# A change to a kernel

A Trainium2 kernel in raw Bass. Each change is traced through the code before it is run; then its result is given, and at the end why.

## The inputs

From the reference program:

~~~python
D_MODEL = 1024
BATCH = 1
SEQ = 512
DEPTH = 1
CHUNK = 64
N_PREV_CHUNKS = 8
BAND_CHUNKS = N_PREV_CHUNKS + 1
N_HEADS = 16
HEAD_DIM = 64
D_ATTN = N_HEADS * HEAD_DIM
D_CONV = D_MODEL
CONV_WIDTH = 3
MAX_REL = 256
D_FF = 4 * D_MODEL
N_BRANCHES = 2
EPS = 1e-6
NEG_INF = -1e30
Q_BLOCK = 128
SB_WIDTH = D_MODEL // 2
SB_HEAD_DIM = 64
SB_HEADS = SB_WIDTH // SB_HEAD_DIM
ML_WIDTH = D_MODEL - SB_WIDTH
ML_HEADS = 4
ML_HEAD_DIM = ML_WIDTH // ML_HEADS
MIX_WIDTH = SB_WIDTH + ML_WIDTH
CONV_WIDTH_2 = 4
IN_SIZES = (SB_WIDTH, SB_WIDTH, SB_WIDTH, 2 * ML_WIDTH, ML_WIDTH, ML_WIDTH, ML_HEADS, ML_HEADS)
IN_WIDTH = 3 * SB_WIDTH + 4 * ML_WIDTH + 2 * ML_HEADS
PEER_HEADS = 8
PEER_NKEYS = 128
PEER_EXPERTS = PEER_NKEYS * PEER_NKEYS
PEER_TOPK = 16
PEER_QDIM = 256
PEER_HALF = PEER_QDIM // 2
PEER_TOKEN_BLOCK = 128
N_MOD = 6
_drawn_inputs = setup_inputs
def setup_inputs(seed=0):
    out = dict(first_inputs(seed))
    for name, value in second_inputs(seed + 1).items():
        if name != "x":
            out[name + "_2"] = value
    return out
def setup_inputs(seed=0):
    import zlib
    import numpy as np
    out = dict(_drawn_inputs(seed))
    spreads = {}
    factors = {'q_norm_g': 7.044,
     'k_norm_g': 8.0,
     'conv_b': 3.798,
     'b_gate': 7.142,
     'g_norm1_2': 7.891,
     'b_igate_2': 64.0,
     'b_fgate_2': 3.47,
     'g_q_sb_2': 8.0,
     'g_k_sb_2': 8.0,
     'g_out_sb_2': 45.507,
     'g_out_ml_2': 29.055,
     'g_norm2_2': 12.988}
    for name, (base, spread) in spreads.items():
        noise = np.random.default_rng([zlib.crc32(name.encode()), seed]).standard_normal(out[name].shape)
        drawn = base * np.exp(spread * noise) if base else spread * noise
        out[name] = __import__('jax').numpy.asarray(drawn.astype(out[name].dtype))
    for name, factor in factors.items():
        out[name] = (out[name] * factor).astype(out[name].dtype)
    return out
~~~

## The kernel

This version passes the check below. Parts that the changes do not touch are left out, as marked.

~~~python
from contextlib import ExitStack
import concourse.bass as bass
from concourse import mybir
F32 = mybir.dt.float32
U32 = mybir.dt.uint32
ACT = mybir.ActivationFunctionType
ALU = mybir.AluOpType
AX = mybir.AxisListType
S, D, P = 512, 1024, 128
T, HALVES, TT = 256, 2, 2
KT = D // P
EPS = 1e-6
# ... lines 13 to 15 left out
NH2, HD2 = 8, 64
NML, HDML = 4, 128
SBW = NH2 * HD2
# ... lines 19 to 23 left out
VROW = NML * (HDML + 1)
E = 2 * (VROW - NML * HDML) / T
# ... lines 26 to 102 left out
ENTRIES = []
for _g, (_s0, _s1) in enumerate(GROUPS):
    ENTRIES += range(_s0, _s1)
# ... lines 106 to 112 stand in the diff
for _p, _e in enumerate(ENTRIES):
    _r = _p % NUV0 if _p < CHANGE else (_p - CHANGE + NUV0) % NUV1
    _fills[_r] += 1
# ... lines 116 to 135 left out
def build(nc, a, out):
    ctx = ExitStack()
    with ctx:
        def sb(name, shape, dt=F32):
            return ctx.enter_context(nc.sbuf_tensor(name, shape, dt))
        def sem(name):
            return ctx.enter_context(nc.semaphore(name))
        reg = sb("reg", [P, NUNIT * T])
        ring = sb("ring", [P, NRING, KT, BW])
        uv0 = sb("uv0", [P, NUV0, 2 * D])
# ... lines 146 to 153 left out
        after = sb("after", [P, 2 * P])
        iota16 = sb("iota16", [P, 16])
        singles = sb("singles", [P, 3])
        epsc, unused, q_gain = singles[:, 0:1], singles[:, 1:2], singles[:, 2:3]
        scr = sb("scr", [P, 4, T])
        rstd = sb("rstd", [P, T])
        spare = sb("spare", [P, 4, T])
        toep = sb("toep", [P, 2, 512])
        hroot = sb("hroot", [P, T])
# ... lines 163 to 169 left out
        mod = sb("mod", [P, 48])
# ... lines 171 to 176 left out
        mean_ml = ml_cols[:, 2, :].rearrange("p (e t) -> p e t", t=TT)
        mean_sb = sb("mean_sb", [P, 2 * TT * 4])
# ... lines 179 to 195 left out
        PS = ctx.enter_context(nc.psum_tensor("PS", [P, 8, 512], F32))
# ... lines 197 to 208 left out
        H = units(8, 8)
# ... lines 210 to 226 left out
        half_square = [rstd, hroot]
# ... lines 228 to 242 left out
        UV = [uv0[:, r, :] for r in range(NUV0)] + [ringf[:, r * 2 * D:(r + 1) * 2 * D] for r in range(NRING)]
# ... lines 244 to 263 left out
        def col(name, k=0):
            return par[:, COLS[name] + k:COLS[name] + k + 1]
        w_loaded = [sem(f"w_loaded{r}") for r in range(NRING)]
# ... lines 267 to 274 stand in the diff
        toep_loaded = [sem("toep_loaded0"), sem("toep_loaded1")]
        corner = sem("corner")
        rel_loaded, rel_turned, rel_stored, q_turned = (sem(n) for n in (
            "rel_loaded", "rel_turned", "rel_stored", "q_turned"))
        s_mm, s_max, s_exp, s_rinv, s_norm, p_xpose, p_copy, pv_mm, y_done = (sem(n) for n in (
            "s_mm", "s_max", "s_exp", "s_rinv", "s_norm", "p_xpose", "p_copy", "pv_mm", "y_done"))
        merge_a, merged_done, relu_sq = sem("merge_a"), sem("merged_done"), sem("relu_sq")
        silu_done, ada_acc, ada_mm, mod_done, gain_done = (sem(n) for n in (
            "silu_done", "ada_acc", "ada_mm", "mod_done", "gain_done"))
        conv2, tanh_qk, silu_qk, om_tanh, om_done, kv_stored, kv_loaded = (sem(n) for n in (
            "conv2", "tanh_qk", "silu_qk", "om_tanh", "om_done", "kv_stored", "kv_loaded"))
        gate_mm, gate_act, gate_row, b_xpose, b_copy, ones_col = (sem(n) for n in (
            "gate_mm", "gate_act", "gate_row", "b_xpose", "b_copy", "ones_col"))
        neg_done, z_mm, z_in, sb_ln, sb_sp, r_mm, sb_arg, sb_exp, y_mm, y2_copy = (sem(n) for n in (
            "neg_done", "z_mm", "z_in", "sb_ln", "sb_sp", "r_mm", "sb_arg", "sb_exp", "y_mm", "y2_copy"))
        ml_qk, ml_bc, ml_arg, ml_exp, ml_p, ml_mm, ml_abs, ml_max, ml_rec, ml_y, ml_sq = (sem(n) for n in (
            "ml_qk", "ml_bc", "ml_arg", "ml_exp", "ml_p", "ml_mm", "ml_abs", "ml_max", "ml_rec", "ml_y", "ml_sq"))
        y2_sq, y2_sum, mix_root, mix_rec, mix_norm, mix_xpose, mix_sb, mix_ml = (sem(n) for n in (
            "y2_sq", "y2_sum", "mix_root", "mix_rec", "mix_norm", "mix_xpose", "mix_sb", "mix_ml"))
        sub_loaded, sc_mm, sc_done, top_done, tok_xpose, tok_copy, x_stored = (sem(n) for n in (
            "sub_loaded", "sc_mm", "sc_done", "top_done", "tok_xpose", "tok_copy", "x_stored"))
        cand_done, best_done, gate_arg, gate_exp, gate_inv, gated, picked, routed = (sem(n) for n in (
            "cand_done", "best_done", "gate_arg", "gate_exp", "gate_inv", "gated", "picked", "routed"))
        dot_done, gelu_done, coef_done, diag_done, moe_mm, acc_done, fin_a, fin_b, stored = (sem(n) for n in (
            "dot_done", "gelu_done", "coef_done", "diag_done", "moe_mm", "acc_done", "fin_a", "fin_b", "stored"))
        stored_last = sem("stored_last")
        uv_in = [sem(f"uv_in{r}") for r in range(NUV1)]
# ... lines 302 to 307 left out
        def rms_bank(a_):
            return 6 if a_ == 4 else 4
# ... lines 310 to 399 left out
        def _(gp):
            gp.memset(ones_d[:, :], 1.0 / D).then_inc(consts, 1)
            gp.memset(epsc[:, :], EPS).then_inc(consts, 1)
# ... lines 403 to 458 left out
        def _(pe):
# ... lines 460 to 477 left out
            def weights_block(n, moving, token_major=False, first=True, last=True, fresh=None, single=False, steps=True,
                              ready=None):
                pe.wait_ge(w_loaded[n % NRING], 16 * (n // NRING + 1))
                for t in range(2):
                    if first and LANE_NO[n][t]:
                        pe.wait_ge(evac[LANE[n][t]], LANE_NO[n][t])
                    for k in range(KT):
                        if fresh is not None and t == 0:
                            pe.wait_ge(h_done, fresh + k + 1)
# ... lines 487 to 510 left out
            def h(k):
                return H[:, k, :]
            def rms(a_):
                for k in range(KT):
                    pe.wait_ge(rms_sq, KT * a_ + k + 1)
                    pe.matmul(PS[:, 4, 0:T], ones_d[:, :], scr[:, k % 4, :], start=k == 0, stop=k == KT - 1)\
                        .then_inc(rms_mm, 1)
            def rms_sum(a_, k):
                pe.wait_ge(rms_sq, KT * a_ + k + 1)
                pe.matmul(PS[:, rms_bank(a_), 0:T], ones_d[:, :], scr[:, k % 4, :], start=k == 0, stop=k == KT - 1)\
                    .then_inc(rms_mm, 1)
            def residual_blocks(kind, a_, moving, ready=None):
                j = 0
                for i in range(4):
                    for _ in weights_block(NO[1, kind, i], moving, ready=ready if i == 0 else None):
                        if j >= 3:
                            rms_sum(a_, j - 3)
                        j += 1
                for k in (5, 6, 7):
                    rms_sum(a_, k)
            def head_means(hf, which, j):
                at = NQK * hf + 8 * which + 2 * j
                if j == 0 and which:
                    pe.wait_ge(rt_done, 3 * hf + which)
                pe.wait_ge(sq_done, at + 2)
                for odd in range(2):
                    pe.matmul(PS[64 * odd:64 * odd + 64, 5, 0:T], half_sel[:, 6 - 2 * j:70 - 2 * j],
                              scr[:, 2 * (j % 2) + odd, :], start=j == 0, stop=j == 3, **LAX).then_inc(ms_done, 1)
            def head_spreads(hf, which, j):
                if j == 0:
                    pe.wait_ge(rr_done, 3 * hf + which + 1)
                else:
                    pe.wait_ge(hn_done, NQK * hf + 8 * which + 2 * j)
                for odd in range(2):
                    o = 64 * odd
                    pe.matmul(PS[:, spread_bank(odd), 0:T], spread[o:o + 64, 2 * j:2 * j + 2, :].rearrange("p a b -> p (a b)"),
                              hroot[o:o + 64, :], start=True, stop=True, **LAX).then_inc(hb_done, 1)
            def attention(hf):
                k_, v = K[hf], V[hf]
# ... lines 550 to 616 left out
            def mixers(hf):
                _, _, ab = sb_bufs(hf)
                base, mb, nkt, R0 = NH2 * hf, NML * hf, 2 * hf + 2, 1024
                def logits(c):
                    o = HD2 * (c % 2)
# ... lines 622 to 625 left out
                    for kt in range(nkt):
                        at, qs = causal(hf, kt)
                        k_ = KS0[o:o + HD2, c // 2, kt * P:(kt + 1) * P] if hf and kt < 2 else \
                            KS[o:o + HD2, c // 2, (kt - 2 * hf) * P:(kt - 2 * hf + 1) * P]
                        mm = pe.matmul(PSF[:, at], k_, QS[o:o + HD2, c // 2, qs], start=kt % 2 == 0, stop=True, **LAX)
                    mm.then_inc(z_mm, 1)
                def sums(c):
                    a_ = ab[c % 3]
# ... lines 634 to 636 left out
                    for kt in range(nkt):
                        at, qs = causal(hf, kt)
                        mm = pe.matmul(PSF[:, R0 + at.start:R0 + at.stop], tri[:, :], a_[:, at],
                                       start=kt % 2 == 0, stop=True, **LAX)
                        for k2 in range(kt + 1, nkt):
                            at2, qs2 = causal(hf, k2)
                            mm = pe.matmul(PSF[:, R0 + at.start + qs2.start - qs.start:R0 + at.stop], ones_1[:, 0:P],
                                           a_[:, at2], start=False, stop=True, **LAX)
                    mm.then_inc(r_mm, 1)
                def values(c):
# ... lines 647 to 653 left out
                    for tt in range(TT):
                        c0 = P * tt + HD2 * (c % 2)
                        for kt in range(2 * hf + tt + 1):
                            vv = VS0[:, kt, :] if hf and kt < 2 else VS[:, kt - 2 * hf, :]
                            mm = pe.matmul(PS[:, 4, c0:c0 + HD2], ab[c % 3][:, causal_block(hf, kt, tt)],
                                           vv[:, c * HD2:(c + 1) * HD2], start=kt == 0, stop=kt == 2 * hf + tt, **LAX)
# ... lines 660 to 678 left out
                def ml_values(e):
# ... lines 680 to 686 left out
                    for tt in range(TT):
                        for kt in range(2 * hf + tt + 1):
                            vv = VL0[:, kt, :] if hf and kt < 2 else VL[:, kt - 2 * hf, :]
                            mm = pe.matmul(PS[:, 5, T * tt:T * tt + HDML + 1], wts[:, causal_block(hf, kt, tt)],
                                           vv[:, e * (HDML + 1):(e + 1) * (HDML + 1)],
# ... lines 692 to 747 left out
            def half(hf):
# ... lines 749 to 754 left out
                for which, kind in ((0, K1), (1, V1)):
                    for i in range(4):
                        for t in weights_block(NO[hf, kind, i], h, token_major=kind == V1):
                            j = 2 * i + t
                            if j == 0:
                                head_means(hf, which, 3)
                            elif kind == K1 and t == 0:
                                head_means(hf, 1, i - 1)
                            if 3 <= j < 7:
                                head_spreads(hf, which, j - 3)
# ... lines 765 to 814 left out
                for k in range(KT):
                    for g in range(2):
                        mm = pe.matmul(PS[32 * g:32 * g + NML, 7, 0:T], w_if[:, k, g * NML:(g + 1) * NML], H[:, k, :],
# ... lines 818 to 873 left out
                for g in range(8):
                    src, tt, part = H if g < 4 else X[hf], g % 4 // 2, g % 2
# ... lines 876 to 881 left out
                if hf == 0:
                    for g in range(2):
                        pe.wait_ge(tok_copy, 7 + g)
                        for j in range(4):
                            k = 40 + 4 * g + j
                            mm = pe.matmul(PS[:, 4 + g, j * P:(j + 1) * P], mod[:, k:k + 1].broadcast_to([P, P]),
# ... lines 888 to 896 left out
        def _(act):
            def expert_steps():
                for g in range(NG + 1):
                    if g:
                        act.wait_ge(coef_done, g)
                        for s in range(*GROUPS[g - 1]):
                            if on_pe(s):
# ... lines 904 to 906 left out
                                act.activation(diag[:, n % 4, :], ident[:, :], ACT.Copy, scale=coef[:, s % 16:s % 16 + 1])\
# ... lines 908 to 918 left out
            def gate_exps(item):
                act.wait_ge(gate_arg, item + 1)
                act.activation(soft_e[:, :], soft_e[:, :], ACT.Exp, accum_out=soft_sum[:, 0:1]).then_inc(gate_exp, 1)
# ... lines 922 to 935 left out
            def ready_for(func):
                act.activation(unused[:, :], epsc[:, :], func)
            def ready_for_soft():
                act.preload_act_table_set("natural_log_exp_and_others")
            def rms_square(a_, src, k):
                if k >= 4:
                    act.wait_ge(rms_mm, KT * a_ + k - 3)
# ... lines 943 to 956 stand in the diff
                            rms_square(a_, X[1], 2 * (i // per) + t)
# ... lines 958 to 973 stand in the diff
                    for t in range(2):
                        m = m0 + 2 * i + t
                        tile_wait(act, n, t)
# ... lines 977 to 984 left out
                    tick(hf, kind, i)
            def head_root(hf, which):
                at = NQK * hf + 8 * which
# ... lines 988 to 994 stand in the diff
                    for t in range(2):
                        j = 2 * i + t
                        tile_wait(act, n, t)
# ... lines 998 to 1008 left out
            def attention(hf):
                base = 2 * NH1 * hf
                def exps(i):
# ... lines 1012 to 1015 left out
                    act.activation(PROB[:, i % 4, 0:w], PROB[:, i % 4, 0:w], ACT.Exp, bias=negmax[:, i % 4:i % 4 + 1],
                                   scale=-1.0, accum_out=rowsum[:, i % 4:i % 4 + 1]).then_inc(s_exp, 1)
                def normalise(i):
                    w = (2 * hf + i % TT + 1) * P
                    act.wait_ge(s_rinv, base + i + 1)
                    act.activation(PROB[:, i % 4, 0:w], PROB[:, i % 4, 0:w], ACT.Copy, scale=rinv[:, i % 4:i % 4 + 1])\
# ... lines 1022 to 1031 left out
                def fill_tile(j):
                    kind, i, t = FILL1[j // 8], j % 8 // 2, j % 2
                    n = NO[hf, kind, i]
                    if kind != CP:
                        tile_wait(act, n, t)
                        dst, b = (GCM, 8) if kind == GC else (GA_[hf], 0)
                        act.activation(dst[:, j % 8, :], out_tile(n, t), ACT.Tanh, bias=half_b[:, b + j % 8:b + j % 8 + 1],
                                       scale=0.5).then_inc(evac_sem(n, t), 1)
# ... lines 1040 to 1060 left out
            def half(hf):
                act.wait_ge(rms_mm, KT * (4 * hf + 1))
# ... lines 1063 to 1069 left out
                ready_for(ACT.Exp)
# ... lines 1071 to 1091 left out
                            settle()
                    tick(hf, UP, i)
                if hf:
                    residual_squares(DN, 6)
# ... lines 1096 to 1101 stand in the diff
                        .then_inc(tanh_qk, 1)
                head_squares(hf, Q2, NQK * hf + 16, QS)
                head_squares(hf, K2, NQK * hf + 20, KS)
# ... lines 1105 to 1107 left out
                ready_for_soft()
                act.activation(row_a, row_a, ACT.Exp, scale=-1.0).then_inc(gate_act, 1)
                act.wait_ge(gate_act, 3 * hf + 2)
                act.activation(row_a, row_a, ACT.Ln, bias=ones_1[0:NML, 0:1]).then_inc(gate_act, 1)
# ... lines 1112 to 1127 left out
                ready_for_soft()
                def soft(c):
                    a_ = ab[c % 3]
# ... lines 1131 to 1133 left out
                    act.activation(a_, zb[c % 2], ACT.Abs).then_inc(sb_ln, 1)
                    act.wait_ge(sb_ln, 3 * (base + c) + 1)
                    act.activation(a_, a_, ACT.Exp, scale=-1.0).then_inc(sb_ln, 1)
                    act.wait_ge(sb_ln, 3 * (base + c) + 2)
                    act.activation(a_, a_, ACT.Ln, bias=ones_1[:, 0:1]).then_inc(sb_ln, 1)
# ... lines 1139 to 1143 left out
                def ml_exps(e):
                    act.wait_ge(ml_arg, 8 * hf + nkt * (e + 1))
                    act.activation(wts[:, 0:ncausal(hf)], wts[:, 0:ncausal(hf)], ACT.Exp).then_inc(ml_exp, 1)
# ... lines 1147 to 1152 left out
                def ml_abs_of(e):
                    act.wait_ge(ml_mm, mb + e + 1)
                    act.activation(den[:, e, :], PS[:, 5, :].rearrange("p (t x) -> p t x", x=T)[:, :, HDML], ACT.Abs)\
                        .then_inc(ml_abs, 1)
                def ml_scale(e):
                    act.wait_ge(ml_rec, mb + e + 1)
                    for tt in range(TT):
                        act.activation(mixed_tok(hf, 4 + e, tt), PS[:, 5, T * tt:T * tt + HDML], ACT.Copy,
                                       scale=den[:, e, tt:tt + 1]).then_inc(ml_y, 1)
                    for tt in range(TT):
# ... lines 1163 to 1165 left out
                        act.activation((scr, spare)[tt][:, 3, P:T], mixed_tok(hf, 4 + e, tt), ACT.Square,
                                       accum_out=mean_ml[:, e, tt:tt + 1]).then_inc(ml_sq, 1)
# ... lines 1168 to 1170 left out
                ready_for_soft()
# ... lines 1172 to 1176 left out
                ready_for_soft()
# ... lines 1178 to 1182 left out
                act.activation(em_cols[:, :, :], PS[:, 5, TT * NML:2 * TT * NML].rearrange("p (t h) -> p t h", h=NML), ACT.Exp,
                               scale=-1.0).then_inc(b_copy, 1)
                for c in range(NH2):
                    act.wait_ge(sb_arg, base + c + 1)
                    act.activation(ab[c % 3], zb[c % 2], ACT.Exp).then_inc(sb_exp, 1)
# ... lines 1188 to 1199 left out
                    if kind == VM:
                        dst = VL[:, t, :].rearrange("p (e x) -> p e x", x=HDML + 1)[:, 2 * i:2 * i + 2, 0:HDML]
                        act.activation(dst, out_tile(n, t).rearrange("p (e x) -> p e x", x=HDML), ACT.Copy)\
# ... lines 1203 to 1210 left out
                    if c >= 6:
                        for j in ((0, 1, 2), (3,))[c - 6]:
                            evac_wait(act, NO[hf, OM, j // 2], j % 2)
# ... lines 1214 to 1227 stand in the diff
                if hf:
                    residual_squares(WO2, 7)
# ... lines 1230 to 1235 stand in the diff
                                   PS[:, 4 + m % 2, 0:T].rearrange("p (t n) -> p t n", n=NK),
                                   ACT.Copy).then_inc(sc_done, 1)
                if hf == 0:
                    act.wait_ge(kv_stored, 16)
                for m in range(16):
# ... lines 1241 to 1253 left out
                    else:
                        settle()
                    if (hf, m) == (0, 7):
# ... lines 1257 to 1263 stand in the diff
                    if g < 8:
                        dst = (H2 if g < 4 else XSTAGE)[hf][:, g % 4 // 2, 512 * (g % 2):512 * (g % 2) + 512]
                    else:
# ... lines 1267 to 1280 left out
        def _(dve):
# ... lines 1282 to 1294 left out
            def routing(item):
# ... lines 1296 to 1302 left out
                dve.tensor_tensor(cand.rearrange("p (i j) -> p i j", j=TOPK), side_v[0].unsqueeze(2).broadcast_to(square),
                                  side_v[1].unsqueeze(1).broadcast_to(square), ALU.add).then_inc(cand_done, 1)
# ... lines 1305 to 1327 left out
                dve.tensor_reduce(picks[:, :, :].rearrange("p s k -> p (s k)"), oh, AX.X, ALU.add).then_inc(picked, 1)
                dve.wait_ge(picked, 5 * item + 5)
                dve.scalar_tensor_tensor(experts[:, 16 * it:16 * it + 16], picks[:, 0, :], float(NK), picks[:, 1, :],
                                         ALU.mult, ALU.add).then_inc(routed, 1)
            def gate_weights(item):
                it = item % 16
                dve.wait_ge(gate_exp, item + 1)
                dve.reciprocal(soft_sum[:, 1:2], soft_sum[:, 0:1]).then_inc(gate_inv, 1)
# ... lines 1336 to 1338 left out
            def dot_products(g):
# ... lines 1340 to 1342 left out
                for s in range(s0, s1):
                    u = UV[BUF[s]][:, 0:D]
                    dve.wait_ge(uv_in[BUF[s]], 16 * TIMES[s])
                    dve.tensor_tensor_reduce(out=u, in0=u, in1=H2[s // 256][:, s // NSLOT % 2, :], scale=1.0, scalar=0.0,
                                             op0=ALU.mult, op1=ALU.add, accum_out=dots[:, s % 16:s % 16 + 1])\
# ... lines 1348 to 1358 left out
            def accumulate(g):
                dve.wait_ge(coef_done, g + 1)
                for s in range(*GROUPS[g]):
                    if not on_pe(s):
# ... lines 1363 to 1370 left out
                        else:
                            dve.wait_ge(acc_done, n)
                            dve.scalar_tensor_tensor(acc[:, :], v, c, acc[:, :], ALU.mult, ALU.add).then_inc(acc_done, 1)
            def finish(t):
# ... lines 1375 to 1379 left out
                if shared:
                    dve.tensor_tensor(acc[:, :], PS[:, 6:8, :].rearrange("p b n -> p (b n)"), acc[:, :], ALU.add)\
# ... lines 1382 to 1386 left out
                dve.tensor_tensor(x, x, acc[:, :], ALU.add).then_inc(fin_b, 1)
            def merge_last():
                dve.wait_ge(moe_mm, PE_NO[NS])
                dve.wait_ge(acc_done, NS - 2 - PE_NO[NS - 2])
                dve.tensor_tensor(acc[:, :], PS[:, 6:8, :].rearrange("p b n -> p (b n)"), acc[:, :], ALU.add).then_inc(fin_a, 1)
            def finish_last():
# ... lines 1393 to 1395 left out
                for half_row in range(2):
# ... lines 1397 to 1399 left out
                    dve.tensor_tensor(x[:, cols], x[:, cols], acc[:, cols], ALU.add).then_inc(fin_b, 1)
# ... lines 1401 to 1428 left out
                for _ in range(TICKS[n]):
                    next(experts_dve)
            def only_ticks(hf, *kinds):
# ... lines 1432 to 1457 stand in the diff
                                         ALU.mult, ALU.mult).then_inc(hn_done, 1)
            def attention(hf):
                base = 2 * NH1 * hf
                def biased(i):
# ... lines 1462 to 1467 left out
                    dve.tensor_tensor_reduce(out=PROB[:, i % 4, 0:w], in0=PS[:, i % 3, 0:w],
                                             in1=toep[:, hd % 2, w - 1::-1], scale=1.0, scalar=-NEG,
                                             op0=ALU.add, op1=ALU.min, accum_out=negmax[:, i % 4:i % 4 + 1])\
                        .then_inc(s_max, 1)
                def inverse(i):
# ... lines 1473 to 1475 left out
                    dve.reciprocal(rinv[:, i % 4:i % 4 + 1], rowsum[:, i % 4:i % 4 + 1]).then_inc(s_rinv, 1)
# ... lines 1477 to 1479 left out
                def fill_tile(j):
                    kind, i, t = FILL1[j // 8], j % 8 // 2, j % 2
                    n = NO[hf, kind, i]
                    if kind == CP:
                        tile_wait(dve, n, t)
                        evac_wait(dve, NO[hf, GC, i], t)
                        dve.scalar_tensor_tensor(GCM[:, j % 8, :], GCM[:, j % 8, :], 1.0, out_tile(n, t),
                                                 ALU.add, ALU.mult).then_inc(evac_sem(n, t), 1)
# ... lines 1488 to 1505 left out
            def half(hf):
# ... lines 1507 to 1510 left out
                def modulation(kind):
                    for _, i in zip(range(N_ADA[kind]), ada):
# ... lines 1513 to 1515 left out
                        for k in range(1, KT):
                            dve.wait_ge(ada_acc, KT * i + k)
                            dve.scalar_tensor_tensor(ac, ring[:, n % NRING, k, :], silu_c[:, k:k + 1], ac, ALU.mult, ALU.add)\
                                .then_inc(ada_acc, 1)
                def mod_part(g):
                    c0, c1 = ((0, 2 * ADA_EARLY), (2 * ADA_EARLY, 48))[g]
                    dve.wait_ge(ada_mm, c1)
                    dve.tensor_tensor(mod[:, c0:c1], PS[:, 5, c0:c1], par[:, COLS["b_ada"] + c0:COLS["b_ada"] + c1], ALU.add)\
# ... lines 1524 to 1526 left out
                    dve.scalar_tensor_tensor(gs[:, g, :], mod[:, 24 * g + 8:24 * g + 16], 1.0, par[:, gain:gain + 8],
                                             ALU.add, ALU.mult).then_inc(gain_done, 1)
# ... lines 1529 to 1534 left out
                if hf == 0:
                    dve.wait_ge(rel_loaded, 16)
                    dve.tensor_scalar(REL, REL, -1.0, None, ALU.mult).then_inc(rel_turned, 1)
                    dve.tensor_scalar(q_gain[:, :], col("q_g"), -HD1 ** -0.5, None, ALU.mult).then_inc(q_turned, 1)
# ... lines 1539 to 1546 stand in the diff
                                head_scale(hf, which, j - 3, 1, tiles[:, 2 * j - 5, :], gain)
                        tick(hf, kind, i)
                        modulation(kind)
                if hf == 0:
# ... lines 1551 to 1572 left out
                for i in range(4):
                    n = NO[hf, BG, i]
                    for t in range(2):
# ... lines 1576 to 1580 left out
                        dve.tensor_scalar(c, UC[:, j, 2:T + 2], col("conv_w", 16 + j), col("conv_b", j), ALU.mult, ALU.add)\
                            .then_inc(conv_a, 1)
                        dve.wait_ge(conv_a, 2 * at + 1)
                        dve.scalar_tensor_tensor(c, UC[:, j, 1:T + 1], col("conv_w", 8 + j), c, ALU.mult, ALU.add)\
                            .then_inc(conv_a, 1)
                        dve.wait_ge(conv_a, 2 * at + 2)
                        dve.scalar_tensor_tensor(c, UC[:, j, 0:T], col("conv_w", j), c, ALU.mult, ALU.add).then_inc(conv_b, 1)
# ... lines 1588 to 1592 left out
                for i in range(4):
                    n = NO[hf, AP_, i]
                    for t in range(2):
# ... lines 1596 to 1599 left out
                        dve.scalar_tensor_tensor(tmp[:, j % 2, :], GA_[hf][:, j, :], 1.0, out_tile(n, t), ALU.add, ALU.mult)\
                            .then_inc(evac_sem(n, t), 1)
                        evac_wait(dve, n, t)
                        dve.tensor_tensor(GCM[:, j, :], GCM[:, j, :], tmp[:, j % 2, :], ALU.add).then_inc(merged_done, 1)
                    tick(hf, AP_, i)
                for i in range(4):
                    n = NO[hf, WO, i]
                    for t in range(2):
                        tile_wait(dve, n, t)
# ... lines 1609 to 1615 stand in the diff
                    for t in range(2):
                        k = 2 * (i // 4) + t
                        tile_wait(dve, n, t)
                        dve.tensor_tensor(x[:, k, :], out_tile(n, t), x[:, k, :], ALU.add).then_inc(evac_sem(n, t), 1)
                for i in range(16):
                    tick(hf, UP, i)
                    if (hf, i) == (0, 2):
                        mod_part(0)
                for i in range(16):
# ... lines 1625 to 1631 stand in the diff
                if hf == 0:
                    dve.memset(QKR[:, :, 0:3], 0.0).then_inc(carried, 1)
                else:
                    dve.tensor_copy(QKR[:, :, 0:3], qcarry[:, :, :]).then_inc(carried, 1)
                dve.wait_ge(carried, 8 if hf else 3)
                def conv(j):
# ... lines 1638 to 1643 left out
                    for back in (1, 2, 3):
                        dve.wait_ge(conv2, at + back)
                        dve.scalar_tensor_tensor(c, QKR[:, j, 3 - back:T + 3 - back], col("conv_w_2", 8 * (3 - back) + j), c,
                                                 ALU.mult, ALU.add).then_inc(conv2, 1)
                def silu(j):
                    dve.wait_ge(tanh_qk, 8 * hf + j + 1)
                    dst = (QM[hf] if j < 4 else KM)[:, j % 4, :]
                    dve.scalar_tensor_tensor(dst, dst, 1.0, tmp[:, j % 2, :], ALU.add, ALU.mult).then_inc(silu_qk, 1)
                dve.memset(VL.rearrange("p t (e x) -> p t e x", x=HDML + 1)[:, :, :, HDML], 1.0).then_inc(ones_col, 1)
                only_ticks(hf, Q2, K2)
                for g, row in enumerate((row_b, row_f)):
                    dve.wait_ge(gate_mm, 2 * hf + g + 1)
                    dve.tensor_scalar(row, PS[32 * g:32 * g + NML, 7, 0:T],
                                      par[32 * g:32 * g + NML, COLS["b_i"] + g:COLS["b_i"] + g + 1], None, ALU.add).then_inc(gate_row, 1)
                at = 8 * hf
                def gate_rows(part):
                    if part == 0:
# ... lines 1661 to 1664 left out
                        dve.tensor_tensor_scan(row_a, ones_1[0:NML, :], row_f, carry[:, 0:1] if hf else 0.0,
                                               ALU.mult, ALU.add).then_inc(gate_row, 1)
# ... lines 1667 to 1672 left out
                    if part == 2:
                        dve.wait_ge(gate_row, at + 6)
                        dve.tensor_tensor(row_f, row_a, row_c, ALU.add).then_inc(gate_row, 1)
# ... lines 1676 to 1690 left out
                def qk_scale(m):
                    head_scale(hf, 2, m // 2, m % 2, (QS if m < 4 else KS)[:, m % 4, :], col("q_g_2" if m < 4 else "k_g_2"))
                for j in range(8):
# ... lines 1694 to 1701 stand in the diff
                    else:
                        gate_rows(j)
                    if j == 3:
# ... lines 1705 to 1711 left out
                def logits_in(c):
# ... lines 1713 to 1715 left out
                    dve.scalar_tensor_tensor(zb[c % 2], PSF[:, 0:ncol], HD2 ** -0.5, neg, ALU.mult, ALU.add).then_inc(z_in, 1)
                def softplus(c):
                    dve.wait_ge(sb_ln, 3 * (base + c) + 3)
                    dve.scalar_tensor_tensor(ab[c % 3], zb[c % 2], 0.0, ab[c % 3], ALU.max, ALU.add).then_inc(sb_sp, 1)
                def ml_weights(e):
# ... lines 1721 to 1725 left out
                    for kt in range(nkt):
                        at_, qs = causal(hf, kt)
                        mask = neg[:, at_] if kt < 2 * hf else after[:, 0:at_.stop - at_.start]
                        dve.scalar_tensor_tensor(wts[:, at_], PS[:, 7, qs], b_cols[:, kt, e:e + 1], mask,
                                                 ALU.add, ALU.add).then_inc(ml_arg, 1)
                def ml_product(e):
                    dve.wait_ge(ml_exp, mb + e + 1)
                    dve.wait_ge(ml_qk, mb + e + 1)
                    dve.scalar_tensor_tensor(wts[:, 0:ncol], PSF[:, 0:ncol], 0.25 * HDML ** -0.5, wts[:, 0:ncol],
                                             ALU.mult, ALU.mult).then_inc(ml_p, 1)
                def ml_inverse(e):
# ... lines 1737 to 1740 left out
                    dve.reciprocal(den[:, e, :], den[:, e, :]).then_inc(ml_rec, 1)
                def pair_sums(pair):
                    dve.wait_ge(y2_copy, 4 * hf + pair + 1)
                    dve.tensor_reduce(mean_sb[:, 4 * pair:4 * pair + 4], half_square[pair % 2][:, :].rearrange("p (n d) -> p n d", d=HD2),
                                      AX.X, ALU.add).then_inc(y2_sum, 1)
# ... lines 1746 to 1750 left out
                for c in range(NH2):
# ... lines 1752 to 1763 left out
                    if c % 2:
                        tick(hf, VM if c < 4 else OM, c // 2 % 2)
                        ml_product(c // 2)
# ... lines 1767 to 1774 stand in the diff
                    y = mixed(hf, m).rearrange("p (n d) -> p n d", d=HD2)
                    dve.tensor_tensor(y, y, mean_sb[:, 4 * m:4 * m + 4].unsqueeze(2).broadcast_to([P, 4, HD2]), ALU.mult)\
                        .then_inc(mix_norm, 1)
# ... lines 1778 to 1785 stand in the diff
                    dve.tensor_tensor(y, y, mean_ml[:, e, :].unsqueeze(2).broadcast_to([P, TT, HDML]), ALU.mult)\
                        .then_inc(mix_norm, 1)
                for e in range(NML):
# ... lines 1789 to 1792 left out
                for i in range(4):
                    n = NO[hf, WO2, i]
                    for t in range(2):
                        j = 2 * i + t
                        tile_wait(dve, n, t)
# ... lines 1798 to 1804 stand in the diff
                        dve.wait_ge(sc_done, m + 1)
                        for tt in range(TT):
                            top_list(0, 16 * tt + m, TT * m + tt)
                    if m % 2 == 0:
                        tick(hf, PQ, m // 2)
                    if (hf, m) == (0, 5):
                        dve.wait_ge(top_done, 5 * 4)
                        routing(0)
# ... lines 1813 to 1826 stand in the diff
            assert ticked == [n for n in range(NB) if SEQ[n][1] != ADA]
            dve.wait_ge(tok_copy, 18)
            dve.wait_ge(sc_done, 32)
            for _ in experts_dve:
                pass
def kernel(**inputs):
# ... lines 1833 to 1839 stand in the diff
    def lay_block(kind, i):
        name, c0 = WHERE[kind]
        r0 = 0
# ... lines 1843 to 1877 left out
~~~

## The check

Each version is built for the chip and then run in the instruction-level simulator with its race detector on. The run must end, and the outputs must be finite and agree with the reference within bounds. A version can fail by a data race, a semaphore race, a deadlock, NaN or inf, wrong values, a read of memory that it has not written, or a refusal by the build. The simulator fills memory that was never written with NaN and refuses most reads of bytes that still belong to an earlier tile.

## Change 1, to the kernel above

~~~diff
--- before.py
+++ after.py
@@ -106,7 +106,7 @@
     if _g - 1 in END_GROUP:
         ENTRIES.append(-1 - END_GROUP.index(_g - 1))
 ENTRIES.append(-4)
-NUV0, NUV1, WIDE = 6, 16, 204
+NUV0, NUV1, WIDE = 7, 17, 204
 CHANGE = ENTRIES.index(WIDE)
 BUF, TIMES, BEFORE = {}, {}, {}
 _fills, _held = [0] * NUV1, [None] * NUV1
@@ -267,8 +267,8 @@
         tile_done = sem("tile_done")
         evac = [sem(f"evac{t}") for t in range(6)]
         x_loaded, par_loaded, w_if_loaded, consts = (sem(n) for n in ("x_loaded", "par_loaded", "w_if_loaded", "consts"))
-        rms_sq, rms_mm, rms_sqrt, rms_rec, h_pre, h_done = (sem(n) for n in (
-            "rms_sq", "rms_mm", "rms_sqrt", "rms_rec", "h_pre", "h_done"))
+        rms_sq, rms_mm, rms_ln, rms_rec, h_pre, h_done = (sem(n) for n in (
+            "rms_sq", "rms_mm", "rms_ln", "rms_rec", "h_pre", "h_done"))
         sq_done, ms_done, rt_done, rr_done, hb_done, hn_done = (sem(n) for n in (
             "sq_done", "ms_done", "rt_done", "rr_done", "hb_done", "hn_done"))
         halved, carried, conv_a, conv_b = sem("halved"), sem("carried"), sem("conv_a"), sem("conv_b")
@@ -943,14 +943,22 @@
                 act.activation(scr[:, k % 4, :], src[:, k, :], ACT.Square).then_inc(rms_sq, 1)
             def rms_root(a_):
                 act.wait_ge(rms_mm, KT * (a_ + 1))
-                act.wait_ge(h_done, KT * a_)
-                act.activation(rstd[:, :], PS[:, rms_bank(a_), 0:T], ACT.Sqrt, bias=epsc[:, :]).then_inc(rms_sqrt, 1)
+                if a_:
+                    act.wait_ge(h_done, KT * a_)
+                act.activation(rstd[:, :], PS[:, rms_bank(a_), 0:T], ACT.Ln, bias=epsc[:, :]).then_inc(rms_ln, 1)
+                act.wait_ge(rms_ln, a_ + 1)
+                act.activation(rstd[:, :], rstd[:, :], ACT.Exp, scale=-0.5).then_inc(rms_rec, 1)
+            def rms_shift(a_, g):
+                n0 = KT * (2 * (a_ // 4) + g)
+                for k in range(KT):
+                    act.wait_ge(h_pre, n0 + k + 1)
+                    act.activation(H[:, k, :], H[:, k, :], ACT.Identity, bias=mod[:, 24 * g + k:24 * g + k + 1]).then_inc(h_done, 1)
             def residual_squares(kind, a_):
                 per, last = COUNT[kind] // 4, COUNT[kind] - 1
                 for i in range(COUNT[kind]):
                     settle()
                     if i == last:
-                        ready_for(ACT.Sqrt)
+                        ready_for_soft()
                     if i % per == per - 1:
                         for t in range(2):
                             evac_wait(act, NO[1, kind, i], t)
@@ -958,16 +966,13 @@
                     tick(1, kind, i)
                 rms_root(a_)
             def rms_squares(a_, src, ready):
-                ready_for(ACT.Sqrt)
+                ready_for_soft()
                 for k in range(KT):
                     if k >= 4:
                         act.wait_ge(rms_mm, KT * a_ + k - 3)
                     ready(k)
                     act.activation(scr[:, k % 4, :], src[:, k, :], ACT.Square).then_inc(rms_sq, 1)
-                act.wait_ge(rms_mm, KT * (a_ + 1))
-                if a_:
-                    act.wait_ge(h_done, KT * a_)
-                act.activation(rstd[:, :], PS[:, 4, 0:T], ACT.Sqrt, bias=epsc[:, :]).then_inc(rms_sqrt, 1)
+                rms_root(a_)
             def head_squares(hf, kind, m0, raw, root=None):
                 for i in range(COUNT[kind]):
                     n = NO[hf, kind, i]
@@ -988,7 +993,9 @@
                 act.wait_ge(ms_done, at + 8)
                 if at:
                     act.wait_ge(hb_done, at)
-                act.activation(hroot[:, :], PS[:, 5, 0:T], ACT.Sqrt, bias=epsc[:, :]).then_inc(rt_done, 1)
+                act.activation(hroot[:, :], PS[:, 5, 0:T], ACT.Ln, bias=epsc[:, :]).then_inc(rt_done, 1)
+                act.wait_ge(rt_done, 3 * hf + which + 1)
+                act.activation(hroot[:, :], hroot[:, :], ACT.Exp, scale=-0.5).then_inc(rr_done, 1)
             def evacuate(hf, kind, dst, func=ACT.Copy, root=None, **kw):
                 for i in range(COUNT[kind]):
                     n = NO[hf, kind, i]
@@ -1096,6 +1103,7 @@
                 else:
                     only_ticks(hf, DN)
                     rms_squares(2, X[0], lambda k: evac_wait(act, NO[0, DN, 4 * (k // 2) + 3], k % 2))
+                rms_shift(4 * hf + 2, 0)
                 def tanh_half(j):
                     act.wait_ge(conv2, 4 * (8 * hf + j) + 4)
                     act.activation((QM[hf] if j < 4 else KM)[:, j % 4, :], tmp[:, j % 2, :], ACT.Tanh, scale=0.5)\
@@ -1214,14 +1222,18 @@
                             act.activation(OMT[:, j, :], OMT[:, j, :], ACT.Tanh, scale=0.5).then_inc(om_tanh, 1)
                     elif hf:
                         ready_for_soft()
-                ready_for(ACT.Sqrt)
+                ready_for_soft()
                 pair_copy(3)
                 act.wait_ge(y2_sum, 4 * (hf + 1))
-                act.activation(mean_sb[:, :], mean_sb[:, :], ACT.Sqrt, bias=epsc[:, :], scale=1.0 / HD2).then_inc(mix_root, 1)
+                act.activation(mean_sb[:, :], mean_sb[:, :], ACT.Ln, bias=epsc[:, :], scale=1.0 / HD2).then_inc(mix_root, 1)
+                act.wait_ge(mix_root, 2 * hf + 1)
+                act.activation(mean_sb[:, :], mean_sb[:, :], ACT.Exp, scale=-0.5).then_inc(mix_rec, 1)
                 ml_abs_of(NML - 1)
                 ml_scale(NML - 1)
                 act.wait_ge(ml_sq, 2 * NML * (hf + 1))
-                act.activation(mean_ml[:, :, :], mean_ml[:, :, :], ACT.Sqrt, bias=epsc[:, :], scale=1.0 / HDML).then_inc(mix_root, 1)
+                act.activation(mean_ml[:, :, :], mean_ml[:, :, :], ACT.Ln, bias=epsc[:, :], scale=1.0 / HDML).then_inc(mix_root, 1)
+                act.wait_ge(mix_root, 2 * hf + 2)
+                act.activation(mean_ml[:, :, :], mean_ml[:, :, :], ACT.Exp, scale=-0.5).then_inc(mix_rec, 1)
                 for m in range(4):
                     act.wait_ge(mix_xpose, 8 * hf + 2 * (m // 2) + 2)
                     act.activation(mixed(hf, m), mixed_bank(m), ACT.Copy, scale=col("g_out_sb", m)).then_inc(mix_sb, 1)
@@ -1230,6 +1242,7 @@
                 else:
                     only_ticks(hf, WO2)
                     rms_squares(3, X[0], lambda k: evac_wait(act, NO[0, WO2, k // 2], k % 2))
+                rms_shift(4 * hf + 3, 1)
                 def score_copy(m):
                     act.wait_ge(sc_mm, 16 * hf + m + 1)
                     act.activation(SCORES.rearrange("p (t m) n -> p t m n", m=16)[:, :, m, :],
@@ -1257,7 +1270,7 @@
                         gate_exps(0)
                 score_copy(15)
                 if hf == 0:
-                    ready_for(ACT.Sqrt)
+                    ready_for_soft()
                     rms_root(4)
                 for g in range(8 if hf else 10):
                     act.wait_ge(tok_xpose, 10 * hf + g + 1)
@@ -1432,26 +1445,16 @@
                 for kind in kinds:
                     for i in range(COUNT[kind]):
                         tick(hf, kind, i)
-            def rms_inverse(a_):
-                dve.wait_ge(rms_sqrt, a_ + 1)
-                dve.reciprocal(rstd[:, :], rstd[:, :]).then_inc(rms_rec, 1)
             def rms_scale(a_, src, gain):
                 dve.wait_ge(rms_rec, a_ + 1)
                 for k in range(KT):
                     dve.scalar_tensor_tensor(H[:, k, :], src[:, k, :], gain(k), rstd[:, :], ALU.mult, ALU.mult)\
                         .then_inc(h_done, 1)
             def rms_modulate(a_, g, src):
-                n0 = KT * (2 * (a_ // 4) + g)
                 dve.wait_ge(rms_rec, a_ + 1)
                 for k in range(KT):
                     dve.scalar_tensor_tensor(H[:, k, :], src[:, k, :], gs[:, g, k:k + 1], rstd[:, :],
                                              ALU.mult, ALU.mult).then_inc(h_pre, 1)
-                    dve.wait_ge(h_pre, n0 + k + 1)
-                    dve.tensor_scalar(H[:, k, :], H[:, k, :], mod[:, 24 * g + k:24 * g + k + 1], None, ALU.add)\
-                        .then_inc(h_done, 1)
-            def head_inverse(hf, which):
-                dve.wait_ge(rt_done, 3 * hf + which + 1)
-                dve.reciprocal(hroot[:, :], hroot[:, :]).then_inc(rr_done, 1)
             def head_scale(hf, which, j, odd, tile, gain):
                 dve.wait_ge(hb_done, NQK * hf + 8 * which + 2 * j + 2)
                 dve.scalar_tensor_tensor(tile, tile, gain, PS[:, spread_bank(odd), 0:T],
@@ -1539,8 +1542,6 @@
                     dve.wait_ge(q_turned, 1)
                 for which, kind, tiles, gain in ((0, K1, Q, q_gain[:, 0:1]), (1, V1, K[hf], col("k_g"))):
                     for i in range(4):
-                        if i == 1:
-                            head_inverse(hf, which)
                         for j in (2 * i, 2 * i + 1):
                             if 3 <= j < 7:
                                 head_scale(hf, which, j - 3, 0, tiles[:, 2 * j - 6, :], gain)
@@ -1609,7 +1610,6 @@
                         dve.scalar_tensor_tensor(x[:, 2 * i + t, :], out_tile(n, t), 0.5, x[:, 2 * i + t, :],
                                                  ALU.mult, ALU.add).then_inc(evac_sem(n, t), 1)
                     tick(hf, WO, i)
-                rms_inverse(4 * hf + 1)
                 rms_scale(4 * hf + 1, x, lambda k: col("norm2", k))
                 def residual(i):
                     n = NO[hf, DN, i]
@@ -1625,7 +1625,6 @@
                     if i % 4 == 3:
                         residual(i)
                     tick(hf, DN, i)
-                rms_inverse(4 * hf + 2)
                 rms_modulate(4 * hf + 2, 0, x)
                 if hf == 0:
                     mod_part(1)
@@ -1694,8 +1693,6 @@
                     conv(j)
                     if j:
                         silu(j - 1)
-                    if j == 2:
-                        head_inverse(hf, 2)
                     if j >= 4:
                         qk_scale(2 * (j - 4))
                         qk_scale(2 * (j - 4) + 1)
@@ -1767,8 +1764,6 @@
                     elif hf:
                         next(experts_dve)
                 pair_sums(3)
-                dve.wait_ge(mix_root, 2 * hf + 1)
-                dve.reciprocal(mean_sb[:, :], mean_sb[:, :]).then_inc(mix_rec, 1)
                 ml_inverse(NML - 1)
                 dve.wait_ge(mix_rec, 2 * hf + 1)
                 for m in range(4):
@@ -1778,8 +1773,6 @@
                 for i in range(4):
                     dve.wait_ge(om_tanh, 4 * hf + i + 1)
                     dve.tensor_scalar(OMT[:, i, :], OMT[:, i, :], 0.5, 0.5, ALU.mult, ALU.add).then_inc(om_done, 1)
-                dve.wait_ge(mix_root, 2 * hf + 2)
-                dve.reciprocal(mean_ml[:, :, :], mean_ml[:, :, :]).then_inc(mix_rec, 1)
                 dve.wait_ge(mix_rec, 2 * hf + 2)
                 for e in range(NML):
                     y = mixed(hf, 4 + e).rearrange("p (n d) -> p n d", d=HDML)
@@ -1798,7 +1791,6 @@
                         dve.scalar_tensor_tensor(x[:, j, :], out_tile(n, t), mod[:, 16 + j:17 + j], x[:, j, :],
                                                  ALU.mult, ALU.add).then_inc(evac_sem(n, t), 1)
                     tick(hf, WO2, i)
-                rms_inverse(4 * hf + 3)
                 rms_modulate(4 * hf + 3, 1, x)
                 for m in range(16):
                     if hf == 0:
@@ -1813,14 +1805,12 @@
                 if hf == 0:
                     gate_weights(0)
                     dve.wait_ge(top_done, 5 * 32)
-                    rms_inverse(4)
                     dve.wait_ge(tok_xpose, 4)
                     rms_scale(4, X[1], lambda k: col("norm1", k))
                     dve.wait_ge(tok_copy, 10)
             dve.wait_ge(par_loaded, 16)
             dve.tensor_scalar(half_b[:, :], par[:, COLS["b_gate"]:COLS["b_gate"] + 16], 0.5, None, ALU.mult).then_inc(halved, 1)
             dve.wait_ge(consts, 18)
-            rms_inverse(0)
             rms_scale(0, X[0], lambda k: col("norm1", k))
             half(0)
             half(1)
@@ -1833,7 +1823,7 @@
     import numpy as np
     import concourse.bacc as bacc
     from concourse.bass_utils import run_bass_kernel_spmd as run
-    nc = bacc.Bacc("TRN2", target_bir_lowering=False, num_devices=1)
+    nc = bacc.Bacc("TRN2", target_bir_lowering=False, num_devices=1, dynamic_dma_scratch_size=8192)
     def arr(name):
         v = np.asarray(inputs[name])
         return v[0] if name.endswith("_2") and v.ndim > 1 else v
~~~

### Trace

1. Hunks in order.
   - `NUV0, NUV1` go 6, 16 to 7, 17. This touches `uv0`, `UV`, `uv_in` and the fill plan.
   - `rms_sqrt` is renamed `rms_ln`.
   - `rms_root` becomes Ln then Exp on ACT, and ACT now increments `rms_rec`. `rms_shift` is new: ACT adds `mod` to `H` and increments `h_done`. `residual_squares` and `rms_squares` preload the soft set, and `rms_squares` calls `rms_root`.
   - `head_root` becomes Ln then Exp on `hroot`, with `rr_done` from ACT.
   - `rms_shift(4 * hf + 2, 0)` and `rms_shift(4 * hf + 3, 1)` are added.
   - `mean_sb` and `mean_ml` roots become Ln and Exp on ACT, with `mix_rec` from ACT.
   - `ready_for(ACT.Sqrt)` becomes the soft preload in two more places.
   - On DVE, `rms_inverse`, `head_inverse`, both `mix_root` reciprocals, and the add inside `rms_modulate` go, with all their calls.
   - `Bacc` gets `dynamic_dma_scratch_size=8192`.

2. Space. `uv0` is `[P, NUV0, 2 * D]` in F32, so one more slot is 2048 × 4 = 8192 bytes per partition. The Trainium skill's SBUF page puts the descriptor carveout at 16 KiB per partition. Setting it to 8192 frees exactly 8192, so the net growth is zero. Is the smaller ring too small? By the DMA page a descriptor is 16 bytes and each of the two rings lies on 16 partitions, so 8192 bytes per partition still holds thousands of descriptors, against 128 rows per gather and at most 17 slots. How the builder polices the ring is not shown.

3. Slot plan. The printed line of `UV` lists NUV0 slots of `uv0` and then NRING of the ring, so its length grows by one, as NUV1 does. `_p % NUV0` cycles 0..6 before `CHANGE`. At `_p = CHANGE` the index is 7 % 17 = 7, the first ring slot. Ten fills later, 17 % 17 = 0 returns to `uv0`. `_fills` and `_held` are sized by NUV1, and `uv_in` has `range(NUV1)`. `TIMES` and `BEFORE` are filled in omitted lines from the same names, so the plan follows the constants. Fewer reuses before `CHANGE` only loosen the waits there.

4. Names. Is `rms_sqrt` or a removed function still used? The printed calls were `rms_inverse(0)`, `4 * hf + 1`, `+ 2`, `+ 3` and `(4)`, and `head_inverse` for which 0, 1 and 2. All are deleted, and no printed line retains `rms_sqrt`.

5. `rms_root` for a_ = 0: wait `rms_mm` 8, Ln from bank 4 into `rstd`, `rms_ln` 1, wait 1, Exp in place, `rms_rec` 1. DVE `rms_scale(0)` waits `rms_rec` 1. Skipping the `h_done` wait at 0 drops a wait for zero. For a_ = 4 the bank is 6, as before; for 1, 2, 3, 5, 6, 7 it is 4, the bank that `rms_squares` hard-coded. Ln then Exp with scale −0.5 is (mean + eps)^−0.5, the old sqrt and reciprocal. The in-place read-after-write is guarded by the `rms_ln` wait.

6. `epsc` at the first root: the removed `ready_for(ACT.Sqrt)` read `epsc` earlier in the same ACT stream. That read already had to follow the memset, so the later Ln does too; the wait itself is left out.

7. `h_done` now has two incrementing engines. Can a wait be met by the wrong one? DVE gives 1..8 (a_ = 0) and 9..16 (a_ = 1). ACT `rms_root(2)` waits `h_done` 16 before `rms_shift(2)` gives 17..24. `rms_root(3)` waits 24, and `rms_shift(3)` gives 25..32. `rms_root(4)` waits 32 and then sends `rms_rec` 5, which DVE needs before 33..40. a_ = 5: `rms_root` waits 40, and DVE gives 41..48. a_ = 6: ACT waits 48 and gives 49..56. a_ = 7: it waits 56 and gives 57..64. Every handover is ordered in both directions, and the totals that PE meets by `fresh + k + 1` are unchanged.

8. `h_pre` numbers. `n0` is KT × (2 × (a_ // 4) + g): 0, 8, 16, 24 for a_ = 2, 3, 6, 7. Only DVE increments it, eight per call. For k = 0 of a_ = 6 ACT waits 17; for k = 7 of a_ = 7 it waits 32, the final count. Each ACT rewrite of `H[:, k, :]` follows DVE's write of that tile.

9. Does ACT see `mod` written? `mod_part` writes `mod`, and `gs` is derived from it on DVE. `rms_modulate` reads `gs` and then increments `h_pre`. The old DVE add read the same `mod` columns after the same point, so the completion waits of the omitted lines 1524 to 1526 stand before it; `h_pre` carries that to ACT. `mod_part(1)`, which DVE may now reach while ACT shifts, writes columns from `2 * ADA_EARLY`. Part 0 must hold columns 8..15 for `gs[:, 0]`, so it does not touch 0..7.

10. Later writers. `rms_scale(4)` on DVE rewrites `H`: it waits `rms_rec` 5, after `rms_shift(3)` in ACT order with `h_done` 32 waited, and `tok_xpose` 4 for PE's reads. `rstd` doubles as `half_square[0]`; ACT has waited the last `h_pre` of the modulation, which covers DVE's reads of `rstd`.

11. Deadlock on the new ACT wait? `rms_shift(2)` needs DVE `rms_modulate(2)`, which needs `rms_rec` 3, already issued by ACT, and the residual evacuations on which ACT's squares had waited. For hf = 0 the gains come from `mod_part(0)` at UP block 2, before DN. `rms_shift(3)` follows the WO2 evacuations in the same way. PE waiting for `h_done` is not needed by either, so no cycle forms.

12. `hroot`. Ln raises `rt_done` to 3·hf + which + 1 (1, 2, 3, then 4, 5, 6), and ACT waits exactly that. Exp raises `rr_done` to the same value, which `head_spreads` waits. PE's reuse of bank 5 needs only `rt_done`, after the Ln read; Exp no longer reads PSUM. The overwrite of `hroot` is held by `hb_done` `at`. DVE now reaches `hroot` only through PE's spread.

13. Mixer roots. ACT waits `y2_sum` 4, Ln, `mix_root` 1, waits 1, Exp, `mix_rec` 1. Then it runs `ml_abs_of(3)`, `ml_scale(3)`, waits `ml_sq` 8, Ln to `mix_root` 2, Exp to `mix_rec` 2. DVE does `pair_sums(3)`, `ml_inverse(3)` and then waits `mix_rec` 1. It never blocks the `y2_sum` or `ml_rec` that ACT needs. In half 1 the numbers are 3 and 4, with `y2_sum` 8 and `ml_sq` 16.

14. Operands. Identity takes a `[P, 1]` F32 bias from SBUF, and Ln takes PSUM input with an `epsc` bias; the Trainium skill's ScalarE page allows both, and lists one set holding exp and ln. Outputs are SBUF F32. With eps 1e-6 the Ln argument is positive, and Ln of it is at least about −13.8, so no NaN arises. Exp's ulp-scale error is small beside a sum-of-squares norm.

15. Weighing. No fault is found in printed lines. The riskiest new access is ACT's in-place `H[:, k, :]` shift, closed by `act.wait_ge(h_pre, n0 + k + 1)` and, for the mixed counts, `act.wait_ge(h_done, KT * a_)`. What remains open is the builder's handling of the halved scratch, and the omitted fill-plan and gather lines. The forecast is a pass.

Verdict before the run: it passes the check (chance of passing: 84 in 100).

### Result

The version failed with a data race.

~~~text
PsumBankConflict: PSUM bank conflict (core 0): PE WRITE(PS) and the earlier DVE READ(PS) both use PSUM bank 4, partitions 0-31, and nothing orders them: the earlier instruction is DVE instruction #76 and engine PE is only synchronized with DVE instructions through #75.
Prior Instruction I-12338 : DVE TensorScalarPtr wait:S[hb_done]>=8 out=[dt.float32@reg_set+5632:[[20736, 128], [1, 256]]] in=[dt.float32@reg_set+5632:[[20736, 128], [1, 256]], dt.float32@singles_set+2:[[3, 128], [1, 1]], dt.float32@PS_set+2048:[[4096, 128], [1, 256]]] op0=AluOpType.mult reverse0=False op1=AluOpType.mult reverse1=False apply_transpose=False is_tensor_scalar_addr=False is_scalar_tensor_tensor=True is_tensor_tensor_scan=False negate_second_output=False  update:S[hn_done]++1
Current Instruction I-3002 :  PE Matmult wait:S[rr_done]>=2 out=[dt.float32@PS_set+2048:[[4096, 128], [1, 256]]] in=[dt.float32@hroot_set:[[256, 64], [1, 256]], dt.float32@spread_set:[[512, 64], [1, 128]]] start_tensor_calc=True stop_tensor_calc=True tile_size=(64, 128) tile_position=(0, 0)  update:S[hb_done]++1
~~~

## Trying a fix

The message pairs a PE matmul that waits `rr_done` >= 2, so `head_spreads(0, 1, 0)`, with DVE #76, a `head_scale` that waits `hb_done` >= 8 and increments `hn_done`: a last read of the first group's spreads, in bank 4. For `j == 0` PE waits only `rr_done`. DVE used to send it from `head_inverse`, after its earlier scales. The added `rr_done` Exp sends it from ACT, which proves only that `hroot` is ready. Step 12 checked that value, not the bank's reader. The repair adds the DVE ordering before the first spread of each group after the first: `hn_done` at `NQK * hf + 8 * which`, as for later `j`. For `which == 2` the old increment also followed DVE's gate-row reads of bank 7; `spread_bank` is left out, so a `gate_row` wait is added in case its second bank is 7.

~~~diff
--- before.py
+++ after.py
@@ -539,4 +539,8 @@
             def head_spreads(hf, which, j):
                 if j == 0:
+                    if hf or which:
+                        pe.wait_ge(hn_done, NQK * hf + 8 * which)
+                    if which == 2:
+                        pe.wait_ge(gate_row, 8 * hf + 2)
                     pe.wait_ge(rr_done, 3 * hf + which + 1)
                 else:
~~~

Each first spread now follows all eight scales of the previous group, across halves too. No cycle should arise: the old DVE `head_inverse` stood after those scales and after both gate-row adds, so PE already depended on them through `rr_done`. The count 8 per group matches `qk_scale` and both K1 and V1 loops. What remains is another DVE read that the old increment ordered, in left-out lines, or a fault behind this one, such as the halved scratch. Chance of passing: 79 in 100.

The patched version passed the check.

The run confirms that `hn_done` before the first spread cures the reported conflict and that the counts bring no deadlock; the patched version was not run on a chip. The `gate_row` wait rests on a guess at the left-out `spread_bank`. No run tested it alone, and the message does not call for it, so it is order beyond the fault shown. The change itself stays whole.

## Why change 1 failed

A write to a PSUM bank by one engine must be ordered after every earlier read of that bank, in the same quadrant, by another engine. A semaphore supplies that order only if its increment follows the read. The message and the code give this rule.

Before the change, `head_inverse` stood on DVE behind the previous group's `head_scale` calls, so `rr_done` carried the order. ACT's Ln waits for PE's own matmuls in `ms_done` and `hb_done`, and its Exp waits only for that Ln in `rt_done`, so `rr_done` brings PE no news of DVE's last scales.

The Trainium skill's PSUM page says a chip does not arbitrate a TensorE write against a VectorE read of one bank and quadrant, and raises PSUM_COLLISION, so a schedule that overlaps them is harmed; whether this one overlaps on a chip was not tried.

The trace in hindsight. Step 12 went wrong. It checked `rr_done` for its values, and for `hroot` itself, and said "PE's reuse of bank 5 needs only `rt_done`", which leaves out the spread banks. Its last sentence, "DVE now reaches `hroot` only through PE's spread", is false: `half_square = [rstd, hroot]`, and `pair_sums` reads `hroot` on DVE for odd pairs, though ACT's wait on `y2_sum` keeps that harmless.

No step visited the banks of `spread_bank(odd)`, which `head_spreads` writes right after the wait. The printed branch `if j == 0:` with `rr_done` and `else:` with `hn_done` shows that `j` 0 alone lacks a wait on the reader. `head_scale` prints the read, `PS[:, spread_bank(odd), 0:T]`, and the diff prints the removal of `head_inverse` from the DVE queue.

Step 15 then ranked the `H` shift as the riskiest access and so repeated the omission. Step 7 did ask the right question, who increments and what follows, but only of `h_done`.

To carry over. When a change moves a semaphore's increment to another engine, list everything the old engine had issued before it, and check that each waiter is still ordered, by this wait or another, after those of the accesses that conflict with what it does next, above all the reads of PSUM banks that it overwrites.
